# A change to a kernel

A Trainium2 kernel in raw Bass. Each change is traced through the code before it is run; then its result is given, and at the end why.

## The inputs

From the reference program:

~~~python
D_MODEL = 1024
BATCH = 1
SEQ = 512
DEPTH = 2
GRID_W = 64
CTX_LEN = 256
N_EVEN = (DEPTH + 1) // 2
N_ODD = DEPTH // 2
MLA_HEADS = 8
MLA_Q_RANK = 384
MLA_KV_RANK = 256
MLA_NOPE = 64
MLA_ROPE = 32
MLA_V = 64
MLA_QK = MLA_NOPE + MLA_ROPE
GQA_HEADS = 8
GQA_KV_HEADS = 2
GQA_DIM = 64
EVEN_SPLITS = (MLA_Q_RANK, MLA_KV_RANK, MLA_ROPE, GQA_HEADS * GQA_DIM,
               GQA_KV_HEADS * GQA_DIM, GQA_KV_HEADS * GQA_DIM)
EVEN_IN = sum(EVEN_SPLITS)
EVEN_MIX = MLA_HEADS * MLA_V + GQA_HEADS * GQA_DIM
MLSTM_HEADS = 8
MLSTM_QK = 64
MLSTM_V = 128
MLSTM_CONV = 3
MLSTM_CHUNK = 64
ODD_SPLITS = (2 * MLSTM_HEADS * MLSTM_QK, MLSTM_HEADS * MLSTM_V, MLSTM_HEADS * MLSTM_V, 4 * MLSTM_HEADS)
ODD_IN = sum(ODD_SPLITS)
D_FF = 2816
FFN_CONV = 3
Q_BLOCK = 128
ROPE_THETA = 10000.0
EPS = 1e-6
CHUNK = 64
N_A_LAYERS = DEPTH // 2
N_B_LAYERS = DEPTH - N_A_LAYERS
D_RNN = D_MODEL
N_LRU_BLOCKS = 8
LRU_BLOCK = D_RNN // N_LRU_BLOCKS
CONV_WIDTH = 4
LRU_C = 8.0
N_HEADS = 8
def setup_inputs(seed=0):
    out = dict(first_inputs(seed))
    for name, value in second_inputs(seed + 1).items():
        if name != "x":
            out[name + "_2"] = value
    return out
def setup_inputs(seed=0):
    import zlib
    import numpy as np
    out = dict(_drawn_inputs(seed))
    spreads = {}
    factors = {'norm1_g': 3.262,
     'ffn_conv_b': 7.068,
     'mla_qa_g': 8.0,
     'mla_kva_g': 7.062,
     'mla_q_g': 8.0,
     'mla_k_g': 8.0,
     'gqa_q_g': 8.0,
     'gqa_k_g': 8.0,
     'ml_conv_b': 7.579,
     'ml_out_g': 2.991,
     'ffn1_norm_2': 4.966,
     'ffn2_norm_2': 5.804,
     'mix_norm_2': 3.497,
     'rec_b_a_2': 8.0,
     'rec_b_x_2': 8.0,
     'kv_norm_2': 4.44,
     'k_norm_2': 8.0,
     'q_norm_2': 8.0,
     'lambda_q1_2': 6.787,
     'lambda_q2_2': 12.041,
     'sub_norm_2': 131.707}
    for name, (base, spread) in spreads.items():
        noise = np.random.default_rng([zlib.crc32(name.encode()), seed]).standard_normal(out[name].shape)
        drawn = base * np.exp(spread * noise) if base else spread * noise
        out[name] = __import__('jax').numpy.asarray(drawn.astype(out[name].dtype))
    for name, factor in factors.items():
        out[name] = (out[name] * factor).astype(out[name].dtype)
    return out
~~~

## The kernel

This version passes the check below. Parts that the changes do not touch are left out, as marked.

~~~python
from contextlib import ExitStack
import numpy as np
import concourse.bass as bass
from concourse import mybir
F32 = mybir.dt.float32
F32R = mybir.dt.float32r
ALU = mybir.AluOpType
ACT = mybir.ActivationFunctionType
AX = mybir.AxisListType
P = 128
D = 1024
KT = 8
NL = 512
# ... lines 14 to 23 left out
def vec_columns():
    at, n = {}, 0
    for name, k in [
# ... lines 27 to 30 left out
        ("ffn1_norm_2", 16), ("ffn2_norm_2", 16), ("mix_norm_2", 16), ("rec_conv_w_2", 32),
# ... lines 32 to 38 left out
VEC_AT, NVEC = vec_columns()
def weight_chunks():
    down = [1024] * 16 + [768] * 8
    return {
        "ada0": [1024] * 48, "ada1": [1024] * 48,
        "up0": [1024] * 44, "down0": down, "up1": [1024] * 44, "down1": down,
        "att_in": [1024] * 12, "qb": [1152 // 2] * 4, "kb": [1024], "vb": [1024], "att_out": [1024] * 8,
        "ml_g": [1024], "ml_qk": [1024] * 8, "ml_v": [1024] * 8, "ml_o": [1024] * 8, "ml_out": [1024] * 8,
        "s_up10": [1024] * 44, "s_down10": down, "s_up20": [1024] * 44, "s_down20": down,
        "s_up11": [1024] * 44, "s_down11": down, "s_up21": [1024] * 44, "s_down21": down,
        "rec_in": [1024] * 16, "rec_g": [1024] * 2, "rec_out": [1024] * 8,
        "wk": [1024] * 8, "wv": [1024] * 8, "wq": [1024] * 8, "wo": [1024] * 8,
# ... lines 51 to 61 left out
class Engine:
    def __init__(self, e, sem, serial=False):
        self.e, self.sem, self.n, self.seen, self.serial = e, sem, 0, {}, serial
    def wait(self, *tokens):
        for t in tokens:
            if t is None:
                continue
            if isinstance(t, list):
                self.wait(*t)
                continue
            sem, value, key = t
            if self.seen.get(key, 0) < value:
                self.seen[key] = value
                self.e.wait_ge(sem, value)
    def done(self, ins):
        self.n += 1
        ins.then_inc(self.sem, 1)
        token = (self.sem, self.n, id(self))
# ... lines 80 to 84 left out
        self.ap, self.free = ap, []
# ... lines 86 to 97 left out
def split_plan():
    order = []
    def whole(name):
        order.extend((name, i) for i in range(len(CHUNKS[name])))
    def feed(up, down):
        at = 0
        for g, (a, b) in enumerate(GROUPS):
            upto = min(b + 1, FT)
            order.extend((up, i) for i in range(2 * at, 2 * upto))
            at = upto
            order.extend((down, 8 * g + m) for m in range(8))
    whole("att_in")
    whole("att_out")
    feed("up0", "down0")
    for name in ("ml_g", "ml_qk", "ml_v", "ml_o", "ml_out"):
        whole(name)
    feed("up1", "down1")
    feed("s_up10", "s_down10")
    whole("rec_in")
    whole("rec_out")
    feed("s_up20", "s_down20")
    whole("wk")
    whole("wv")
    feed("s_up11", "s_down11")
    whole("wq")
    whole("wo")
    feed("s_up21", "s_down21")
    return order
def build(nc, xT, ctxT, vecs, consts, weights, outT, stop=99):
    with ExitStack() as ctx:
        names = [0]
        def alloc(scope, *shape, dt=F32):
            names[0] += 1
            return scope.enter_context(nc.sbuf_tensor(f"t{names[0]}", [P, *shape], dt))
        def alloc_pair(scope, *shape):
            return Pair(alloc(scope, *shape, dt=F32R), alloc(scope, *shape, dt=F32R))
        def sem(name):
            return ctx.enter_context(nc.semaphore(name))
        PE = Engine(nc.tensor, sem("s_pe"))
        VE = Engine(nc.vector, sem("s_ve"))
# ... lines 138 to 147 stand in the diff
        MOD = alloc(ctx, 2, 48, 2)
        GS = alloc(ctx, 2, 2, 8, 2)
        CS = alloc(ctx, 8, 2)
        RS = alloc(ctx, NT)
        MN = alloc(ctx, 8, 8)
        CONST = alloc(ctx, 384)
# ... lines 154 to 166 left out
        raw_sem = [sem(f"s_w{i}") for i in range(RING)]
# ... lines 168 to 216 left out
        def fetch(dst, src, *tokens):
            s = sem(f"s_l{nload[0]}")
# ... lines 219 to 235 left out
        for e in (PE, VE, SC, GP):
            e.wait(t_const, t_vec)
        state = {"x": [t_x] * KT, "xc": [t_xc] * KT}
        def mm_group(out, pairs_, deps):
            PE.wait(*deps)
# ... lines 241 to 253 left out
        t_mod = {}
        def ada_chunk(layer, i):
            s, tl = load(f"ada{layer}", i)
            b = bank()
            w = s.ap.rearrange("p (k n) -> p k n", k=8)
            tm = mm_group(b.ap[:, 0:2], [(w[:, k, :], CS[:, k, :]) for k in range(8)], [tl, t_cs, b.free])
            s.free = [tm]
            VE.wait(tm)
            o = VEC_AT["ada_b"][0] + 48 * layer + i
            t = VE.done(ve.tensor_scalar(MOD[:, layer, i, :], b.ap[:, 0:2], VEC[:, o:o + 1], None, ALU.add))
            b.free = [t]
            part = i // 8
            t_mod[(layer, part)] = t
            if i % 8 == 7 and part in (1, 4):
                which = 0 if part == 1 else 1
                g = VEC_AT[("norm1_g", "norm2_g")[which]][0] + 8 * layer
                VE.wait(t)
                for c in range(2):
                    t = VE.done(ve.scalar_tensor_tensor(
                        out=GS[:, layer, which, :, c], in0=MOD[:, layer, 8 * part:8 * part + 8, c], scalar=1.0,
                        in1=VEC[:, g:g + 8], op0=ALU.add, op1=ALU.mult))
                t_mod[(layer, part)] = t
        def mod(layer, part, m, c):
            return MOD[:, layer, part * 8 + m, c:c + 1]
        side = []
        def run_side(n=1):
            for _ in range(n):
                if side:
                    side.pop(0)()
# ... lines 283 to 286 left out
        def rstd_of(b, rows, n, count, eps, out, tb, deps=()):
            s = tmp.take()
            SC.wait(tb, s.free)
            t = SC.done(sc.activation(s.ap[rows, 0:n], b.ap[rows, 0:n], ACT.Sqrt, bias=eps_ap(eps)[rows, :],
                                      scale=1.0 / count))
            b.free = [t]
            VE.wait(t, *deps)
# ... lines 294 to 296 left out
        rs_free = {}
        def norm(src, dst, n, tok, nk, count, gain, shift, dst_free, rs_off, deps=()):
# ... lines 299 to 308 left out
            tr = rstd_of(b, slice(0, P), n, count, EPS, rs, tb, [rs_free.get(rs_off)])
            out = []
            VE.wait(tr, dst_free, *deps)
            SC.wait(dst_free, *deps)
            for k in range(nk):
                VE.wait(tok[k])
                if not isinstance(dst, Pair):
                    t = VE.done(ve.scalar_tensor_tensor(out=dst[:, k, :], in0=src[:, k, :], scalar=gain(k), in1=rs,
                                                        op0=ALU.mult, op1=ALU.mult))
                    rs_free[rs_off] = t
# ... lines 319 to 325 left out
                rs_free[rs_off] = t
# ... lines 327 to 340 left out
        def norm_main(H, HC, gain_of, shift_of, deps, free):
            r = [norm(X, H, NL, state["x"], 8, D, gain_of(0), shift_of and shift_of(0), free, 0, deps)]
            if HC is not None:
                r.append(norm(XC, HC, NC, state["xc"], 8, D, gain_of(1), shift_of and shift_of(1), free, NL, deps))
            return r
        def second_gain(name, first=0):
            return lambda c: (lambda k: vec(name, first + k))
        def residual(m, seg, b, tb, scale):
            x, key = ((X, "x"), (XC, "xc"))[seg]
            VE.wait(tb, state[key][m])
            t = VE.done(ve.scalar_tensor_tensor(out=x[:, m, :], in0=b.ap[:, 0:x.shape[2]], scalar=scale,
# ... lines 352 to 367 stand in the diff
                    b = bank()
                    PE.wait(t_w, b.free)
                    h, _, n = streams[si]
                    for k in range(KT):
                        PE.wait(t_h[si][k])
                        ins = mm_pair(b.ap[:, 0:n], [(w[:, k, :], h[:, k, :])], k == 0, k == KT - 1)
                    return b, PE.done(ins)
                def up_tile(j):
                    run_side(2)
                    places = []
                    for i in (2 * j, 2 * j + 1):
                        s, t_w = load_pair(up, i)
# ... lines 380 to 382 left out
                    for si, (_, hid, n) in enumerate(streams):
# ... lines 384 to 386 left out
                        if conv is None:
# ... lines 388 to 390 left out
                        else:
                            o = VEC_AT["ffn_conv_w"][0] + 66 * conv + j
                            ob = VEC_AT["ffn_conv_b"][0] + 22 * conv + j
                            SC.wait(t_gate, a.free)
                            t_mid = SC.done(sc.activation(av, gv, ACT.Identity, bias=VEC[:, ob:ob + 1],
                                                          scale=VEC[:, o + 22:o + 23]))
# ... lines 397 to 420 left out
                def down_tile(g, m):
                    k0, k1 = GROUPS[g]
                    s, t_w = load_pair(down, 8 * g + m)
# ... lines 424 to 426 left out
                    for si, (_, hid, n) in enumerate(streams):
# ... lines 428 to 434 left out
                        VE.wait(scale_dep)
                        residual(m, si, b, t_sum, scale(m, si))
# ... lines 437 to 439 left out
                for g, (k0, k1) in enumerate(GROUPS):
                    upto = min(k1 + 1, FT)
                    for j in range(at, upto):
                        up_tile(j)
                    at = upto
# ... lines 445 to 450 stand in the diff
                w = Pair(s.ap.hi.rearrange("p (k n) -> p k n", k=8), s.ap.lo.rearrange("p (k n) -> p k n", k=8))
                PE.wait(tl, tok)
                for si, mix in enumerate(mixes):
                    n = (NL, NC)[si]
                    b = bank()
                    PE.wait(b.free)
                    t = PE.done(mm_pair(b.ap[:, 0:n], [(w[:, k, :], mix[:, k, :]) for k in range(8)], True, True))
# ... lines 458 to 463 stand in the diff
            for si, (h, n, th) in enumerate(streams):
                b = bank()
                PE.wait(tl, th, b.free)
                t = PE.done(mm_pair(b.ap[:, 0:n], [(w[:, k, :], h[:, k, :]) for k in range(8)], True, True))
                s.free = [t]
# ... lines 469 to 520 left out
        def softmax_unit(q, k, nk, scale, causal, v, deps, t_v, prot, trot, finish):
            u = {}
            def scores():
                sb_ = score_banks.take()
                u["b"] = sb_
                PE.wait(deps, sb_[0].free)
                if nk <= 512:
                    u["t"] = PE.done(pe.matmul(sb_[0].ap[:, 0:nk], q, k[:, 0:nk], start=True, stop=True))
                else:
                    PE.wait(sb_[1].free)
                    half = nk // 2
                    pe.matmul(sb_[0].ap[:, 0:half], q, k[:, 0:half], start=True, stop=True)
                    u["t"] = PE.done(pe.matmul(sb_[1].ap[:, 0:half], q, k[:, half:nk], start=True, stop=True))
            def weights_():
# ... lines 535 to 549 left out
                t = VE.done(ve.tensor_scalar(m.ap[:, 1:2], m.ap[:, 0:1], -scale, None, ALU.mult))
                SC.wait(t)
                if causal:
                    GP.wait(p.free)
                    tz = GP.done(gp.memset(p.ap[0:64, nk - 64:nk], 0.0))
                    sc.activation(p.ap[0:64, 0:nk - 64], b0.ap[0:64, 0:nk - 64], ACT.Exp, bias=m.ap[0:64, 1:2],
                                  scale=scale, accum_out=m.ap[0:64, 2:3])
                    t = SC.done(sc.activation(p.ap[64:128, 0:nk], b0.ap[64:128, 0:nk], ACT.Exp,
                                              bias=m.ap[64:128, 1:2], scale=scale, accum_out=m.ap[64:128, 2:3]))
                    b0.free = [t]
                    t = [t, tz]
                elif nk <= 512:
                    t = SC.done(sc.activation(p.ap[:, 0:nk], b0.ap[:, 0:nk], ACT.Exp, bias=m.ap[:, 1:2], scale=scale,
                                              accum_out=m.ap[:, 2:3]))
                    b0.free = [t]
                else:
                    t = SC.done(sc.activation(p.ap[:, 0:nk].rearrange("p (a n) -> p a n", a=2),
                                              ps[:, i0:i0 + 2, 0:nk // 2], ACT.Exp, bias=m.ap[:, 1:2], scale=scale,
# ... lines 568 to 576 left out
            def values():
                b = value_banks.take()
                n = nk // 128
                PE.wait(u["to"], b.free, t_v)
# ... lines 581 to 607 left out
        def even_mixer():
            layer = 0
            with ExitStack() as base:
# ... lines 611 to 622 left out
                t_c, t_g = [], []
                spans = ((NC, NL), (0, NC))
                with ExitStack() as scope:
                    H = alloc_pair(scope, KT, NL)
                    HC = alloc_pair(scope, KT, NC)
                    RG = alloc(scope, 1024)
                    t_rg = fetch(RG[:, :], const("rope_g"))
                    th = norm_main(H, HC, lambda c: (lambda k: GS[:, layer, 0, k, c:c + 1]),
                                   lambda c: (lambda k: mod(layer, 0, k, c)), [t_mod[(0, 0)], t_mod[(0, 1)]], [])
# ... lines 632 to 641 left out
                    for i in range(5):
                        use, toks = keep(C[:, i, :])
                        project("att_in", i, streams, use)
                        run_side(3)
# ... lines 646 to 648 left out
                    def pair_heads(i, g, dsts):
                        def use(si, b, tb):
# ... lines 651 to 661 left out
                            if si == 1:
# ... lines 663 to 668 left out
                                t_g[i][1] = t
# ... lines 670 to 688 left out
                            t_g[i][0] = t
                        return use
                    whole = slice(0, P)
                    for i in range(4):
                        t_g.append([None, None])
# ... lines 694 to 696 left out
                        run_side(3)
                    t_g.append([None, None])
# ... lines 699 to 707 left out
                    for tb in range(6):
                        src, c = (HC, tb) if tb < 2 else (H, tb - 2)
                        b = bank()
                        PE.wait(tl, b.free)
                        t = PE.done(mm_pair(b.ap[:, 0:128],
                                            [(src[:, k, c * 128:(c + 1) * 128], w[:, k, :]) for k in range(8)],
                                            True, True))
# ... lines 715 to 720 stand in the diff
                    for si, (off, n) in enumerate(spans):
                        v = C[:, a0:a1, off:off + n]
                        r = norm(v, v, n, [t_c[k][si] for k in range(a0, a1)], a1 - a0, 128 * (a1 - a0),
                                 lambda k: vec(name, k), None, [], NL * si)
                        for k in range(a0, a1):
                            t_cn[k][si] = r[k - a0]
                with ExitStack() as scope:
                    QL = alloc(scope, 8, NL)
                    QC = alloc(scope, 8, NC)
# ... lines 730 to 736 stand in the diff
                        s = tmp.take()
                        SC.wait(tb, s.free)
                        t = SC.done(sc.activation(s.ap[0:96, 0:n], src, ACT.Square))
                        b2 = bank()
                        tq = mm_group(b2.ap[0:96, 0:n], [(ones[0:96, 0:96], s.ap[0:96, 0:n])], [t, b2.free])
                        s.free = [tq]
# ... lines 743 to 764 left out
                    t_q = [[None] * 2 for _ in range(8)]
                    t_k = [[None] * 2 for _ in range(8)]
# ... lines 767 to 771 left out
                    for h in range(8):
                        for si, (off, n) in enumerate(spans):
# ... lines 774 to 777 left out
                            GP.wait(t_kr, free)
                            tg = GP.done(gp.tensor_copy(K[64:96, h, off:off + n], KR[64:96, off:off + n]))
# ... lines 780 to 783 left out
                            t_k[h][si] = mla_head(dst, [t, tg], n, dst, gk, si == 0, lambda t: None)
                    for c in range(4):
                        s, tl = load("qb", c)
                        w = s.ap[:, 0:576].rearrange("p (h k n) -> p h k n", h=2, k=3)
                        for h2 in range(2):
                            h = 2 * c + h2
                            for si, (off, n) in enumerate(spans):
# ... lines 791 to 797 left out
                                t_q[h][si] = mla_head(b.ap[0:96, 0:n], tb, n, (QL, QC)[si][0:96, h, :], gq, si == 0,
# ... lines 799 to 801 left out
                    for tb in range(6):
# ... lines 803 to 808 left out
                        t_v = SC.done(sc.activation(V[:, tb, :], b.ap, ACT.Copy))
                        b.free = [t_v]
# ... lines 811 to 823 left out
                    for h in range(8):
                        for si, nk in ((0, NT), (1, NC)):
                            for qb in range((4, 2)[si]):
                                q = (QL, QC)[si][0:96, h, qb * 128:(qb + 1) * 128]
                                tb = qb + (2 if si == 0 else 0)
                                units.append(softmax_unit(
                                    q, K[0:96, h, 0:nk], nk, 96.0 ** -0.5, False,
                                    lambda kb, h=h: V[:, kb, 64 * h:64 * h + 64], [t_q[h][si], t_k[h]], t_v,
                                    prot, trot, finish_in(MT[:, tb, 64 * h:64 * h + 64])))
                    for h in range(8):
                        rows = slice(64 * (h % 2), 64 * (h % 2) + 64)
                        g = h // 4
                        for si, nk in ((0, NT), (1, NC)):
                            for qb in range((4, 2)[si]):
                                tb = qb + (2 if si == 0 else 0)
                                units.append(softmax_unit(
                                    GR[rows, h // 2, tb * 128:(tb + 1) * 128], KG[rows, g, 0:nk], nk, 0.125, False,
                                    lambda kb, g=g: VG[:, kb, 64 * g:64 * g + 64], [t_g[h // 2], t_g[4]], t_vg,
                                    prot, trot, finish_in(MT[:, tb, 512 + 64 * h:576 + 64 * h])))
                    run_side(99)
                    run_units(units)
# ... lines 845 to 857 stand in the diff
                QQ = alloc(base, 4, NL)
                V = alloc(base, 6, 1024)
                O = alloc(base, 8, NL)
                G = alloc(base, NT)
# ... lines 862 to 875 stand in the diff
                    def gate(si, b, t):
                        off, n = spans[si]
                        SC.wait(t)
                        t = SC.done(sc.activation(GATE[:, off:off + n], b.ap[:, 0:n], ACT.Identity,
                                                  bias=vec("ml_gate_b")))
# ... lines 881 to 893 left out
                    wt = [rs_free.get(0), rs_free.get(NL)]
                    for d in range(2):
# ... lines 896 to 898 left out
                        t = SC.done(sc.activation(a, F[rows, :], ACT.Abs))
                        SC.wait(t)
                        t = SC.done(sc.activation(a, a, ACT.Exp, scale=-1.0))
                        SC.wait(t)
                        t = SC.done(sc.activation(a, a, ACT.Ln, bias=1.0))
# ... lines 904 to 909 stand in the diff
                        o = o8.ap[rows, :]
                        t = VE.done(ve.memset(o, 1.0))
                        VE.wait(t)
                        f0, f1 = F[rows, 0:NC], F[rows, NC:NT]
                        g1, mm = G[rows, NC:NT], M[rows, :]
# ... lines 915 to 927 left out
                        t = VE.done(ve.tensor_scalar(mx, mx, 0.0, None, ALU.max))
                        VE.wait(t)
                        t = VE.done(ve.tensor_tensor_scan(mm, g1, g1, mx, ALU.max, ALU.max))
                        VE.wait(t)
                        t = VE.done(ve.tensor_tensor(F[rows, NC:NT], F[rows, NC:NT], M[rows, :], ALU.add))
# ... lines 933 to 939 stand in the diff
                        b = bank()
                        PE.wait(t_dir, b.free)
                        for q in range(4):
                            for w_, src in ((0, M[rows, q * 128:(q + 1) * 128]),
                                            (1, F[rows, NC + q * 128:NC + (q + 1) * 128])):
# ... lines 945 to 953 left out
                    wo = VEC_AT["ml_conv_w"][0]
                    bo = VEC_AT["ml_conv_b"][0]
                    for m in range(8):
                        ts = []
                        def conv(si, b, t, m=m, ts=ts):
# ... lines 959 to 962 left out
                            t = SC.done(sc.activation(dst, gv, ACT.Identity, bias=VEC[:, bo + m:bo + m + 1],
                                                      scale=VEC[:, wo + 8 + m:wo + 9 + m]))
                            VE.wait(t)
                            t = VE.done(ve.scalar_tensor_tensor(out=dst[:, 1:n], in0=gv[:, 0:n - 1],
                                                                scalar=VEC[:, wo + m:wo + m + 1], in1=dst[:, 1:n],
                                                                op0=ALU.mult, op1=ALU.add))
                            VE.wait(t)
                            t = VE.done(ve.scalar_tensor_tensor(out=dst[:, 0:n - 1], in0=gv[:, 1:n],
                                                                scalar=VEC[:, wo + 16 + m:wo + 17 + m],
# ... lines 972 to 975 left out
                        project("ml_qk", m, streams[0:1] if m < 4 else streams, conv)
                        t_qk.append(ts)
                    t_v = []
                    def keep_v(c, tb, b, t):
# ... lines 980 to 982 left out
                        t_v.append(t)
# ... lines 984 to 987 left out
                    t_o = []
                    for m in range(8):
                        def gate_o(si, b, t, m=m):
# ... lines 991 to 993 left out
                            t_o.append(t)
                        project("ml_o", m, streams[0:1], gate_o)
                with ExitStack() as scope:
                    HT = alloc(scope, 4, 1024)
                    with ExitStack() as inner:
                        CM = alloc(inner, 1280)
                        GB = alloc(inner, 2, 2, NT)
                        MG = alloc(inner, 2, 2, NL)
# ... lines 1002 to 1009 stand in the diff
                        masks = [CM[:, 0:128], CM[:, 128:256]]
                        selm = CM[:, 256:1280].rearrange("p (h n) -> p h n", h=8)
                        gb_free = [[], []]
                        t_gb = {}
                        def spread(h):
# ... lines 1015 to 1033 left out
                        def unit(h, q, d):
# ... lines 1035 to 1095 left out
                            def values():
                                b = value_banks.take()
                                PE.wait(u["to"], b.free, t_v)
# ... lines 1099 to 1113 left out
                                t_ht[key]["h"] = t
                                b.free = [t]
                                u["m"].free = [t]
                                if d == 1:
                                    t_ht[key]["ss"] = square_sum(dst, 8 * q + h, t)
                            return dict(scores=scores, weights=weights_, turn=turn_, values=values)
# ... lines 1120 to 1128 stand in the diff
                        t = VE.done(ve.scalar_tensor_tensor(out=s.ap, in0=b.ap, scalar=vec("ml_out_g", k),
                                                            in1=O[:, k, :], op0=ALU.mult, op1=ALU.mult))
# ... lines 1131 to 1137 stand in the diff
            t = SC.done(sc.activation(s.ap[:, 0:128], v, ACT.Square, accum_out=SM[:, 32 + col:33 + col]))
            s.free = [t]
            return t
        def scale_rows(HT, count, eps, toks):
            c = SM[:, 32:64]
            SC.wait(toks)
            t = SC.done(sc.activation(c, c, ACT.Sqrt, bias=eps_ap(eps), scale=1.0 / count))
# ... lines 1145 to 1149 left out
            for q in range(4):
                for h in range(8):
                    v = HT[:, q, h * 128:(h + 1) * 128]
                    r = SM[:, 32 + 8 * q + h:33 + 8 * q + h]
                    if h % 2:
                        out.append(VE.done(ve.tensor_scalar(v, v, r, None, ALU.mult)))
# ... lines 1156 to 1169 stand in the diff
                with ExitStack() as scope:
                    H = alloc_pair(scope, KT, NL)
                    th = norm_main(H, None, second_gain("mix_norm_2"), None, [], free)[0]
                    for m in range(16):
                        def use(si, b, t, m=m):
                            SC.wait(t)
# ... lines 1176 to 1182 left out
                            t = SC.done(sc.activation(r, b.ap, ACT.Identity, bias=VEC[:, bo + m:bo + m + 1],
                                                      scale=VEC[:, wo + 24 + m:wo + 25 + m]))
                            for q in range(3):
                                sh = 3 - q
                                VE.wait(t)
                                t = VE.done(ve.scalar_tensor_tensor(out=r[:, sh:NL], in0=b.ap[:, 0:NL - sh],
                                                                    scalar=VEC[:, wo + 8 * q + m:wo + 8 * q + m + 1],
                                                                    in1=r[:, sh:NL], op0=ALU.mult, op1=ALU.add))
                            b.free = [t]
                            t_rec.append(t)
                        project("rec_in", m, [(H, NL, th)], use)
# ... lines 1194 to 1200 stand in the diff
                def step(ins):
                    t = VE.done(ins)
                    VE.wait(t)
                    return t
                VE.wait(t)
                step(ve.tensor_scalar(u, z, 2.0, None, ALU.add))
# ... lines 1207 to 1236 left out
                t_a, t_m2 = [], []
                for m in range(8):
                    SC.wait(t_ri[m])
                    tT = SC.done(sc.activation(MU[:, m, :], AA[:, m, :], ACT.Tanh, scale=acc[:, m:m + 1]))
                    t_a.append(SC.done(sc.activation(AA[:, m, :], AA[:, m, :], ACT.Exp, scale=u[:, m:m + 1])))
# ... lines 1242 to 1244 left out
                    step(ve.tensor_scalar(q.ap, MU[:, m, :], 1.0, None, ALU.add))
                    step(ve.reciprocal(q.ap, q.ap))
                    t = VE.done(ve.scalar_tensor_tensor(out=MU[:, m, :], in0=MU[:, m, :], scalar=2.0, in1=q.ap,
                                                        op0=ALU.mult, op1=ALU.mult))
                    q.free = [t]
# ... lines 1250 to 1257 stand in the diff
                        GP.wait(t_ri[m], t_rec[m])
                        tg = GP.done(gp.tensor_tensor(BX[:, m, :], BX[:, m, :], REC[:, m, :], ALU.mult))
                        VE.wait(tq, tg)
                        t = VE.done(ve.tensor_tensor(BX[:, m, :], BX[:, m, :], MU[:, m, :], ALU.mult))
                        VE.wait(t, t_a[m])
                        t = VE.done(ve.tensor_tensor_scan(REC[:, m, :], AA[:, m, :], BX[:, m, :], 0.0, ALU.mult,
                                                          ALU.add))
# ... lines 1265 to 1271 stand in the diff
            SC.wait(tb, s.free)
            t = SC.done(sc.activation(s.ap, b.ap, ACT.Square))
            b2 = bank()
            tq = mm_group(b2.ap, [(bones, s.ap)], [t, b2.free])
            s.free = [tq]
# ... lines 1277 to 1293 left out
            t = VE.done(ve.tensor_tensor(dst, q.ap, u.ap, ALU.add))
            q.free = [t]
            u.free = [t]
            return t
        def rope2(scope, free):
# ... lines 1299 to 1308 stand in the diff
                for h in range(8):
                    def use(si, b, t, h=h):
                        t_k[h] = qk_tile(b, t, vec("k_norm_2"), KS[:, h, :], R2, rot2, t_r2)
                    project("wk", h, [(H, NL, th)], use)
                t_v = []
                def keep_v(c, tb, b, t):
                    SC.wait(t)
                    t = SC.done(sc.activation(VS[:, tb, 512 * c:512 * c + 512], b.ap, ACT.Copy))
                    b.free = [t]
# ... lines 1318 to 1324 stand in the diff
                LM = SM[:, 64:72]
                cols = [VEC_AT[x][0] for x in ("lambda_q1_2", "lambda_q2_2", "lambda_k1_2", "lambda_k2_2")]
                t = VE.done(ve.tensor_tensor(LM[0:64, 0:2], VEC[0:64, cols[0]:cols[0] + 2],
                                             VEC[0:64, cols[2]:cols[2] + 2], ALU.mult))
                b = bank()
# ... lines 1330 to 1337 left out
                t2 = VE.done(ve.tensor_scalar(LM[:, 5:6], vec("q_norm_2"), 0.125, None, ALU.mult))
                t3 = VE.done(ve.tensor_scalar(LM[:, 6:7], vec("sub_norm_2"), 1.0 - LAMBDA_INIT, None, ALU.mult))
                VE.wait(t, t2, t3)
                SC.wait(t3)
                neg_lam, q_gain, o_gain = LM[:, 4:5], LM[:, 5:6], LM[:, 6:7]
# ... lines 1343 to 1349 stand in the diff
                        def use(si, b, t, h=h):
                            t_q[h] = qk_tile(b, t, q_gain, Q[:, h, :], R2, rot2, t_r2)
                        project("wq", h, [(H, NL, th)], use)
                t_ht = {}
# ... lines 1354 to 1363 stand in the diff
                            if comp == 0:
                                t = VE.done(ve.tensor_scalar(dst, b.ap[:, 0:128], m[:, 3:4], None, ALU.mult))
                                t_ht[(h, q)] = t
                                b.free = [t]
                                slot.free = [t]
# ... lines 1369 to 1378 left out
                    for h in range(8):
                        for q in range(4):
                            for comp in range(2):
                                rows = slice(64 * comp, 64 * comp + 64)
                                units.append(softmax_unit(
                                    Q[rows, h, q * 128:(q + 1) * 128], KS[rows, h, :], 128 * (q + 1), 1.0, True,
                                    lambda kb, h=h: VS[:, kb, h * 128:(h + 1) * 128], [t_q[h], shared["k"][h]],
                                    shared["v"], prot, trot, finish_in(h, q, comp)))
# ... lines 1387 to 1395 stand in the diff
                    t1 = SC.done(sc.activation(hi, b.ap, ACT.Copy, scale=o_gain))
                    VE.wait(t1)
                    t2 = VE.done(ve.scalar_tensor_tensor(out=lo, in0=b.ap, scalar=o_gain, in1=hi.bitcast(F32),
                                                         op0=ALU.mult, op1=ALU.subtract))
# ... lines 1400 to 1441 stand in the diff
            sp_wait(state["x"][m])
            nc.sync.dma_start(out[:, m, :], X[:, m, :]).then_inc(s_out, 16)
        nc.sync.wait_ge(s_out, 16 * KT)
def _columns(w, n):
    k = w.shape[0] // P
    return w.reshape(k, P, w.shape[1] // n, n).transpose(2, 1, 0, 3)
# ... lines 1448 to 1454 left out
def _layout(i):
    w = {}
    for l in range(2):
        w[f"ada{l}"] = _columns(i["ada_w"][l], 128)
        w[f"up{l}"] = _up(i["ffn_w_up"][l][:, :2816], i["ffn_w_up"][l][:, 2816:])
        w[f"down{l}"] = _down(i["ffn_w_down"][l])
        for f in (1, 2):
            w[f"s_up{f}{l}"] = _up(i[f"ffn{f}_w_gate_2"][l], i[f"ffn{f}_w_up_2"][l])
            w[f"s_down{f}{l}"] = _down(i[f"ffn{f}_w_down_2"][l])
# ... lines 1464 to 1471 left out
    w["att_out"] = _columns(i["att_w_out"][0], 128)
# ... lines 1473 to 1479 left out
    w["ml_out"] = _columns(i["ml_w_out"][0], 128)
    w["rec_in"] = _columns(i["rec_w_in_2"][0], 128)
    w["rec_g"] = np.stack([i["rec_w_a_2"][0], i["rec_w_x_2"][0]]).transpose(0, 2, 1, 3)
    w["rec_out"] = _columns(i["rec_w_out_2"][0], 128)
# ... lines 1484 to 1486 left out
    w["wo"] = _columns(i["attn_w_o_2"][0], 128)
# ... lines 1488 to 1512 left out
def _constants():
# ... lines 1514 to 1529 left out
    def half(d):
# ... lines 1531 to 1540 left out
    put("rot_2", np.kron(np.eye(2), half(64)))
# ... lines 1542 to 1585 left out
~~~

## The check

Each version is built for the chip and then run in the instruction-level simulator with its race detector on. The run must end, and the outputs must be finite and agree with the reference within bounds. A version can fail by a data race, a semaphore race, a deadlock, NaN or inf, wrong values, a read of memory that it has not written, or a refusal by the build. The simulator fills memory that was never written with NaN and refuses most reads of bytes that still belong to an earlier tile.

## Change 1, to the kernel above

~~~diff
--- before.py
+++ after.py
@@ -138,10 +138,6 @@
         SC = Engine(nc.scalar, sem("s_sc"))
         GP = Engine(nc.gpsimd, sem("s_gp"), serial=True)
         pe, ve, sc, gp = PE.e, VE.e, SC.e, GP.e
-        def last(engine):
-            return (engine.sem, engine.n, id(engine))
-        def fence():
-            return [last(e) for e in (PE, VE, SC, GP)]
         X = alloc(ctx, KT, NL)
         XC = alloc(ctx, KT, NC)
         VEC = alloc(ctx, NVEC)
@@ -352,16 +348,14 @@
                                                 in1=x[:, m, :], op0=ALU.mult, op1=ALU.add))
             b.free = [t]
             state[key][m] = t
-        def ffn(up, down, with_ctx, gain_of, shift_of, deps, conv, scale, scale_dep):
+        def ffn(up, down, after, with_ctx, gain_of, shift_of, deps, conv, scale, scale_dep):
             with ExitStack() as scope:
                 h0, hid0 = alloc_pair(scope, KT, NL), alloc_pair(scope, HID, NL)
                 streams = [(h0, hid0, NL)]
                 if with_ctx:
                     h1, hid1 = alloc_pair(scope, KT, NC), alloc_pair(scope, HID, NC)
                     streams.append((h1, hid1, NC))
-                t_phase = fence()
-                t_h = norm_main(h0, h1 if with_ctx else None, gain_of, shift_of, deps, t_phase)
-                SC.wait(t_phase)
+                t_h = norm_main(h0, h1 if with_ctx else None, gain_of, shift_of, deps, after)
                 t_hidden = [[], []]
                 t_group = []
                 def product(si, w, t_w):
@@ -445,6 +439,7 @@
                     for m in range(8):
                         t_down = down_tile(g, m)
                     t_group.append(t_down)
+            return t_down
         def project_out(name, mixes, tok, scale, scale_dep):
             for m in range(8):
                 s, tl = load_pair(name, m)
@@ -458,6 +453,7 @@
                     VE.wait(scale_dep)
                     residual(m, si, b, t, scale(m, si))
                 s.free = [t]
+            return t
         def project(name, i, streams, use):
             s, tl = load_pair(name, i)
             w = Pair(s.ap.hi.rearrange("p (k n) -> p k n", k=8), s.ap.lo.rearrange("p (k n) -> p k n", k=8))
@@ -715,6 +711,7 @@
                         s.free = [t]
                         SC.wait(t)
                         t_vg = SC.done(sc.activation(VG[:, tb, :], b.ap[:, 0:128], ACT.Copy))
+                        t_last_h = t
                         b.free = [t_vg]
                 t_cn = [[None] * 2 for _ in range(5)]
                 for a0, a1, name in ((0, 3, "mla_qa_g"), (3, 5, "mla_kva_g")):
@@ -730,7 +727,7 @@
                     K = alloc(scope, 8, NT)
                     V = alloc(scope, 6, 512)
                     RM = alloc(scope, 1024)
-                    free = fence()
+                    free = [t_last_h, t_g[4][0]]
                     t_rm = fetch(RM[:, :], const("rope_m"), free)
                     VE.wait(free)
                     def mla_head(src, tb, n, dst, g, rope, on_free):
@@ -845,13 +842,10 @@
                 with ExitStack() as scope:
                     M = alloc_pair(scope, KT, NL)
                     MC = alloc_pair(scope, KT, NC)
-                    free = fence()
-                    SC.wait(free)
-                    VE.wait(free)
                     t = turn_mix(lambda tb: MT[:, tb, :], [2, 3, 4, 5], M, t_mix)
                     t += turn_mix(lambda tb: MT[:, tb, :], [0, 1], MC, t_mix)
-                    project_out("att_out", [M, MC], t, lambda m, si: mod(0, 2, m, si), t_mod[(0, 2)])
-        def odd_mixer():
+                    return project_out("att_out", [M, MC], t, lambda m, si: mod(0, 2, m, si), t_mod[(0, 2)])
+        def odd_mixer(free):
             layer = 1
             with ExitStack() as base:
                 KK = alloc(base, 4, NT)
@@ -862,14 +856,12 @@
                 F = alloc(base, NT)
                 M = alloc(base, NL)
                 COL = alloc(base, 2, 2, 4, 8)
-                free = fence()
                 with ExitStack() as scope:
                     H = alloc_pair(scope, KT, NL)
                     HC = alloc_pair(scope, KT, NC)
                     GATE = alloc(scope, NT)
                     th = norm_main(H, HC, lambda c: (lambda k: GS[:, layer, 0, k, c:c + 1]),
                                    lambda c: (lambda k: mod(layer, 0, k, c)), [t_mod[(1, 0)], t_mod[(1, 1)]], free)
-                    GP.wait(free)
                     streams = [(H, NL, th[0]), (HC, NC, th[1])]
                     spans = ((NC, NL), (0, NC))
                     t_gate = []
@@ -904,6 +896,7 @@
                         VE.wait(t, t_gf[d][0], t_gf[d][1])
                         t = VE.done(ve.scalar_tensor_tensor(out=F[rows, :], in0=F[rows, :], scalar=0.0, in1=a,
                                                             op0=ALU.min, op1=ALU.subtract))
+                        rs_free[0] = rs_free[NL] = t
                         VE.wait(t)
                         o8 = tmp.take()
                         VE.wait(o8.free)
@@ -933,7 +926,6 @@
                         t2 = VE.done(ve.tensor_scalar(M[rows, :], M[rows, :], -1.0, None, ALU.mult))
                         SC.wait(t)
                         t = SC.done(sc.activation(F[rows, NC:NT], F[rows, NC:NT], ACT.Exp, scale=-1.0))
-                        rs_free[0] = rs_free[NL] = last(VE)
                         t_dir.append([t, t2])
                     for d in range(2):
                         rows = slice(32 * d, 32 * d + 8)
@@ -1002,8 +994,7 @@
                         prot = Rotor([Slot(alloc(inner, NT)[:, :]) for _ in range(3)])
                         drot = Rotor([Slot(alloc(inner, NT)[:, :]) for _ in range(2)])
                         trot = Rotor([Slot(alloc(inner, NT)[:, :]) for _ in range(2)])
-                        free = fence()
-                        SC.wait(free)
+                        free = t_o[-1]
                         VE.wait(free)
                         co = CONST_AT["mask_f"][0]
                         t_cm = fetch(CM[:, :], consts[:, co:co + 1280], free)
@@ -1120,9 +1111,6 @@
                         run_units([unit(h, q, d) for h in range(8) for q in range(4) for d in range(2)])
                     toks = scale_rows(HT, 128.0, EPS, [x["ss"] for x in t_ht.values()])
                     MX = alloc_pair(scope, KT, NL)
-                    free = fence()
-                    SC.wait(free)
-                    VE.wait(free)
                     def use(k, b, n, t):
                         s = tmp.take()
                         VE.wait(t, s.free, t_o[k])
@@ -1131,7 +1119,7 @@
                         b.free = [t]
                         return pair_from(s, s.ap, MX.hi[:, k, :], MX.lo[:, k, :], t)
                     t = turn_mix(lambda tb: HT[:, tb, :], [0, 1, 2, 3], None, toks, use)
-                    project_out("ml_out", [MX], t, lambda m, si: mod(1, 2, m, 0), t_mod[(1, 2)])
+                    return project_out("ml_out", [MX], t, lambda m, si: mod(1, 2, m, 0), t_mod[(1, 2)])
         def square_sum(v, col, t):
             s = tmp.take()
             SC.wait(t, s.free)
@@ -1156,14 +1144,13 @@
                     else:
                         out.append(SC.done(sc.activation(v, v, ACT.Copy, scale=r)))
             return out
-        def recurrent():
+        def recurrent(free):
             with ExitStack() as base:
                 GATE = alloc(base, 8, NL)
                 REC = alloc(base, 8, NL)
                 BX = alloc(base, 8, NL)
                 AA = alloc(base, 8, NL)
                 MU = alloc(base, 8, NL)
-                free = fence()
                 wo = VEC_AT["rec_conv_w_2"][0]
                 bo = VEC_AT["rec_conv_b_2"][0]
                 t_gate, t_rec = [], []
@@ -1194,7 +1181,6 @@
                 lo = VEC_AT["rec_lambda_2"][0]
                 lam = VEC[:, lo:lo + 8]
                 z, u, v, acc = SM[:, 32:40], SM[:, 40:48], SM[:, 48:56], SM[:, 56:64]
-                VE.wait(fence())
                 t = SC.done(sc.activation(z, lam, ACT.Abs))
                 SC.wait(t)
                 t = SC.done(sc.activation(z, z, ACT.Exp, scale=-1.0))
@@ -1250,8 +1236,6 @@
                     t_m2.append(t)
                 with ExitStack() as scope:
                     MX = alloc_pair(scope, KT, NL)
-                    free = fence()
-                    SC.wait(free)
                     t_out = []
                     for m in range(8):
                         tq = SC.done(sc.activation(MU[:, m, :], MU[:, m, :], ACT.Sqrt))
@@ -1265,7 +1249,7 @@
                         VE.wait(t, t_gate[m])
                         t = VE.done(ve.tensor_tensor(GATE[:, m, :], GATE[:, m, :], REC[:, m, :], ALU.mult))
                         t_out.append(pair_from(Slot(None), GATE[:, m, :], MX.hi[:, m, :], MX.lo[:, m, :], t))
-                    project_out("rec_out", [MX], t_out, lambda m, si: 1.0, None)
+                    return project_out("rec_out", [MX], t_out, lambda m, si: 1.0, None)
         shared = {}
         def qk_tile(b, tb, gain, dst, R2, rot2, t_r2):
             s = tmp.take()
@@ -1299,10 +1283,9 @@
             R2 = alloc(scope, 1024)
             rot = alloc(scope, 128)
             return R2, rot[:, :], [fetch(R2[:, :], const("rope_2"), free), fetch(rot[:, :], const("rot_2"), free)]
-        def shared_kv(KS, VS):
+        def shared_kv(KS, VS, free):
             with ExitStack() as scope:
                 H = alloc_pair(scope, KT, NL)
-                free = fence()
                 R2, rot2, t_r2 = rope2(scope, free)
                 th = norm_main(H, None, second_gain("kv_norm_2"), None, [], free)[0]
                 t_k = [None] * 8
@@ -1318,7 +1301,8 @@
                     t_v.append(t)
                 token_rows("wv", 2, [lambda k, tb=tb: H[:, k, tb * 128:(tb + 1) * 128] for tb in range(4)], keep_v)
                 shared.update(k=t_k, v=t_v)
-        def diff_attention(KS, VS):
+                return [t_v[-1], t_k[7]]
+        def diff_attention(KS, VS, free):
             with ExitStack() as base:
                 Q = alloc(base, 8, NL)
                 HT = alloc(base, 4, 1024)
@@ -1343,7 +1327,6 @@
                 t_q = [None] * 8
                 with ExitStack() as scope:
                     H = alloc_pair(scope, KT, NL)
-                    free = fence()
                     R2, rot2, t_r2 = rope2(scope, free)
                     th = norm_main(H, None, second_gain("mix_norm_2", 8), None, [], free)[0]
                     for h in range(8):
@@ -1354,10 +1337,9 @@
                 with ExitStack() as scope:
                     prot = Rotor([Slot(alloc(scope, NL)[:, :]) for _ in range(3)])
                     trot = Rotor([Slot(alloc(scope, NT)[:, :]) for _ in range(3)])
-                    free = fence()
-                    VE.wait(free)
-                    SC.wait(free)
-                    GP.wait(free)
+                    VE.wait(t_q[7])
+                    SC.wait(t_q[7])
+                    GP.wait(t_q[7])
                     def finish_in(h, q, comp):
                         dst = HT[:, q, h * 128:(h + 1) * 128]
                         def finish(b, m, slot):
@@ -1387,9 +1369,6 @@
                     run_units(units)
                 toks = scale_rows(HT, 128.0, SUB_EPS, list(t_ht.values()))
                 MX = alloc_pair(base, KT, NL)
-                free = fence()
-                SC.wait(free)
-                VE.wait(free)
                 def use(k, b, n, t):
                     hi, lo = MX.hi[:, k, :], MX.lo[:, k, :]
                     SC.wait(t)
@@ -1400,42 +1379,31 @@
                     b.free = [t2]
                     return t2
                 t = turn_mix(lambda tb: HT[:, tb, :], [0, 1, 2, 3], None, toks, use)
-                project_out("wo", [MX], t, lambda m, si: 1.0, None)
+                return project_out("wo", [MX], t, lambda m, si: 1.0, None)
         for i in range(16):
             ada_chunk(0, i)
         side.extend([lambda i=i: ada_chunk(0, i) for i in range(16, 48)])
-        even_mixer()
-        if stop > 1:
-            side.extend([lambda i=i: ada_chunk(1, i) for i in range(48)])
-            ffn("up0", "down0", True, lambda c: (lambda k: GS[:, 0, 1, k, c:c + 1]),
-                lambda c: (lambda k: mod(0, 3, k, c)), [t_mod[(0, 3)], t_mod[(0, 4)]],
-                0, lambda m, si: mod(0, 5, m, si), t_mod[(0, 5)])
-            run_side(99)
-        if stop > 2:
-            odd_mixer()
-        if stop > 3:
-            ffn("up1", "down1", False, lambda c: (lambda k: GS[:, 1, 1, k, c:c + 1]),
-                lambda c: (lambda k: mod(1, 3, k, c)), [t_mod[(1, 3)], t_mod[(1, 4)]],
-                1, lambda m, si: mod(1, 5, m, si), t_mod[(1, 5)])
+        after = even_mixer()
+        side.extend([lambda i=i: ada_chunk(1, i) for i in range(48)])
+        after = ffn("up0", "down0", after, True, lambda c: (lambda k: GS[:, 0, 1, k, c:c + 1]),
+                    lambda c: (lambda k: mod(0, 3, k, c)), [t_mod[(0, 3)], t_mod[(0, 4)]],
+                    0, lambda m, si: mod(0, 5, m, si), t_mod[(0, 5)])
+        run_side(99)
+        after = odd_mixer(after)
+        after = ffn("up1", "down1", after, False, lambda c: (lambda k: GS[:, 1, 1, k, c:c + 1]),
+                    lambda c: (lambda k: mod(1, 3, k, c)), [t_mod[(1, 3)], t_mod[(1, 4)]],
+                    1, lambda m, si: mod(1, 5, m, si), t_mod[(1, 5)])
         half = lambda m, si: 0.5
-        if stop > 4:
-            ffn("s_up10", "s_down10", False, second_gain("ffn1_norm_2"), None, [], None, half, None)
-        if stop > 5:
-            recurrent()
-        if stop > 6:
-            ffn("s_up20", "s_down20", False, second_gain("ffn2_norm_2"), None, [], None, half, None)
-        if stop > 7:
-            with ExitStack() as kept:
-                KS = alloc(kept, 8, NL)
-                VS = alloc(kept, 4, 1024)
-                VE.wait(fence())
-                SC.wait(fence())
-                shared_kv(KS, VS)
-                ffn("s_up11", "s_down11", False, second_gain("ffn1_norm_2", 8), None, [], None, half, None)
-                if stop > 8:
-                    diff_attention(KS, VS)
-        if stop > 9:
-            ffn("s_up21", "s_down21", False, second_gain("ffn2_norm_2", 8), None, [], None, half, None)
+        after = ffn("s_up10", "s_down10", after, False, second_gain("ffn1_norm_2"), None, [], None, half, None)
+        after = recurrent(after)
+        after = ffn("s_up20", "s_down20", after, False, second_gain("ffn2_norm_2"), None, [], None, half, None)
+        with ExitStack() as kept:
+            KS = alloc(kept, 8, NL)
+            VS = alloc(kept, 4, 1024)
+            after = shared_kv(KS, VS, after)
+            after = ffn("s_up11", "s_down11", after, False, second_gain("ffn1_norm_2", 8), None, [], None, half, None)
+            after = diff_attention(KS, VS, after)
+        ffn("s_up21", "s_down21", after, False, second_gain("ffn2_norm_2", 8), None, [], None, half, None)
         s_out = sem("s_out")
         out = outT.rearrange("(k p) t -> p k t", p=P)
         for m in range(KT):
~~~

### Trace

1. Hunks in order.
 - `last` and `fence` go.
 - `ffn` takes `after` as `dst_free`, loses `SC.wait(t_phase)` and returns `t_down`.
 - `project_out` returns `t`.
 - Even mixer: `t_last_h = t`; `free = [t_last_h, t_g[4][0]]` guards QL, QC, K, V, RM. The waits before M/MC go.
 - Odd mixer: takes `free`, loses `GP.wait(free)`, sets `rs_free` earlier, uses `free = t_o[-1]` for the inner buffers, and loses the waits before MX.
 - `recurrent`: `free` comes in; `VE.wait(fence())` before the SM columns and the wait before MX go.
 - `shared_kv` and `diff_attention`: `free` comes in; `t_q[7]` guards prot/trot; the MX waits go.
 - The driver chains `after` and drops `stop`.

2. Token shape. `Engine.wait` recurses only into lists and treats a tuple as one token. `project_out` returns a PE tuple, `shared_kv` a list, and `norm` calls `VE.wait(tr, dst_free, *deps)` and `SC.wait(dst_free, *deps)`; both forms are legal. `fetch` now gets a bare tuple. Its body is left out, but `Engine.wait` takes a bare tuple as one token, so tuples are a supported form.

3. Does `after` cover SC in `ffn`, where `SC.wait(t_phase)` went? `norm` itself issues `SC.wait(dst_free, *deps)` and `VE.wait(tr, dst_free, ...)` before the k loop, so both writers of h0/h1 are guarded. hid0 is written only after a product, and the product does `PE.wait(t_h[si][k])`, which follows those writes.

4. Is one PE token enough for `after`? The Trainium skill's TensorE page says matmuls start and complete in program order. The last matmul of `att_out` (m=7, si=1) therefore follows every earlier PE read of K, QL, V, prot and M. SC and VE writes to those buffers were awaited by the PE reads. `project_out` has `t` from `PE.done` for the last si, and `residual` does not rebind it. For `ffn`, the return line of `down_tile` is left out; `t_sum` is the token passed to `residual`, and `t_down` already goes into `t_group`.

5. Even mixer, second scope. In words per partition, H is 2*8*512 = 8192, HC 4096, RG 1024: 0..8192, 8192..12288, 12288..13312. The new tiles are QL 0..4096, QC ..6144, K ..12288, V ..15360, RM ..16384. QL, QC and K cover H and HC, which `t_last_h` protects: `t = PE.done(...)` for tb=5 is the last reader. RG is overlaid by V. RG's last rope user is the key head, main stream, whose token is `t_g[4][0]`; the context branch stores `t_g[i][1]` separately.

6. V is written by SC, which has no printed wait on `free`. Is RG still read then? V's matmul reads C after the `mla_kva_g` norm, whose VE instructions come after the rope, and VE also takes `VE.wait(free)`. SC waits for that matmul before the copy. K's rope rows go through `GP.wait(t_kr, free)`. RM's fetch carries `free`. Order holds through PE.

7. M and MC overlay QL, QC, K. `turn_mix` first transposes MT on PE after `t_mix`; its evacuations wait on PE. Those transposes follow every PE read of the attention units in PE order. The contents of `t_mix` are left out, but its role as the dependency for MT is unchanged.

8. Odd mixer start. H and HC take `free` in `norm`. GATE, KK, QQ, V, O are written after projections that read H, hence after `free`. What of GP without its wait? The gate lines 881 to 893 are left out; the printed `t_gf` tokens come from data in GATE, which SC writes after a projection. A GP write with no input cannot be confirmed from the printed lines.

9. `rs_free[0] = rs_free[NL] = t`. The token is the VE `scalar_tensor_tensor` that reads `a`, after Abs, Exp and Ln on SC. The SC passes over `a` precede it through `VE.wait(t, ...)`. For d=1 the value is overwritten by a later VE count, which covers d=0. Printed lines after it use o8, F, G, M, mx, not `a`.

10. Inner scope, `free = t_o[-1]`. Is SC safe without its own wait? `t_o[-1]` is the m=7 `gate_o` token. `ml_o` is the last project on H, and ml_qk and ml_v on HC came earlier in PE order. If the token is SC's own, SC has already waited for that PE group; the line that makes it is left out, but in the other printed callbacks SC waits on PE first. GATE's readers are behind `VE.wait(t, t_gf[d][0], t_gf[d][1])`, long before. VE waits explicitly and CM's fetch carries the token.

11. Odd MX overlays the inner scope. `toks` comes from `scale_rows` over every "ss", each made for d=1 after VE wrote HT from PE values. The transposes follow in PE order, and `use` does `VE.wait(t, s.free, t_o[k])` before `pair_from`. Masks, drot and trot had been consumed by then.

12. `recurrent`, SM[:,32:64]. Old readers are the scalings in `scale_rows`, on VE for odd h and SC for even h. Their tokens `out` feed `turn_mix`, then `ml_out`, then two ffns, on which both SC and VE have since waited. SC's Abs to z is therefore after all reads, and VE's u follows `VE.wait(t)`.

13. Its MX overlays H. The first write, m=0, follows SC's `SC.wait(t)` in `use` at m=15, the last `rec_in` group, and VE's taps on that bank. Both engines have thus seen every read of H end.

14. KS and VS: KS is written by VE at the end of `qk_tile` and VS by SC, each after a wait on a projection of H, so after `free`. R2 and rot fetches carry `free`. The return `[t_v[-1], t_k[7]]` covers the last wv matmul and the last R2 reader; rot is read by PE earlier.

15. `diff_attention`: prot and trot overlay H. `t_q[7]` is the final VE add for h=7, after its rotation matmul and the wq group. VE, SC and GP all wait for it, so `gp.memset` of the causal tile is covered. MX comes after the transposes, and `use` has `SC.wait(t)` then `VE.wait(t1)`. The last ffn takes the PE token of `wo`, after the final reads of KS and VS.

16. Weighing: every removed fence has a replacement token or a chain through PE. The riskiest new access is V over RG in the even mixer, closed by `VE.wait(free)` and the norm-to-matmul chain. The remaining doubt is an unseen GP write early in the odd mixer, which would show as a data race. The forecast is a pass.

Verdict before the run: it passes the check (chance of passing: 80 in 100).

### Result

The version failed with a data race.

~~~text
RaceCondition: Single-core race (core 0)
READ(t82) without proper synchronization with prior op WRITE(t82) which is DVE instruction #2226, but this READ is only synchronized with DVE instructions through #2223.
Prior Instruction I-21400 : DVE TensorScalarPtr wait:S[s_ve]>=2225 out=[dt.float32@t82_set:[[4096, 128], [1, 512]]] in=[dt.float32@t82_set:[[4096, 128], [1, 512]], 2, dt.float32@t11_set+512:[[2048, 128], [1, 512]]] op0=AluOpType.mult reverse0=False op1=AluOpType.mult reverse1=False apply_transpose=False is_tensor_scalar_addr=False is_scalar_tensor_tensor=True is_tensor_tensor_scan=False negate_second_output=False  update:S[s_ve]++1
Current Instruction I-21471 : ACT Activation out=[dt.float32@t82_set:[[4096, 128], [1, 512]]] in=[dt.float32@t82_set:[[4096, 128], [1, 512]], 0, 1, 0] func=ActivationFunctionType.Sqrt  update:S[s_sc]++1
~~~

## Trying a fix

The message names DVE write #2226 to t82, with two mult operations, a scalar 2 and a wait for `s_ve` 2225. That is `out=MU[:, m, :]` at m=0: the reciprocal before it is 2225. The unsynchronized ACT read is the `ACT.Sqrt` over the same `MU[:, 0, :]`, ordered with DVE only through #2223. The first loop saves each write's token in `t_m2`, but no printed line waits on it. SC got the order from `free = fence()` and `SC.wait(free)` before `t_out = []`; the change removed both. Step 13 checked only reuse of H by MX, not this data dependence. A repair must order each square root after the MU write of its own m. `SC.wait(t_m2[m])` at the reader does so without restoring the fence. The other printed sites from `recurrent` onward show no such lost edge.

~~~diff
--- before.py
+++ after.py
@@ -1239,4 +1239,5 @@
                     t_out = []
                     for m in range(8):
+                        SC.wait(t_m2[m])
                         tq = SC.done(sc.activation(MU[:, m, :], MU[:, m, :], ACT.Sqrt))
                         GP.wait(t_ri[m], t_rec[m])
~~~

Each square root now follows the DVE token of the write it reads. All eight writes are issued in the earlier loop and none depends on a square root, so the wait adds no cycle and no space. The risk is a second removed fence that hid a data edge in a left-out line, in the recurrent output, `shared_kv` or `diff_attention`. The printed tokens there cover the reuse of buffers, which makes a pass likely. Chance of passing: 82 in 100.

The patched version passed the check.

The run confirms that each Sqrt is now ordered after the MU write it reads; the patched version was not run on a chip. It cures the fault and keeps every fence removed, giving up only the unordered start of ACT's Sqrt, which was never valid. The run also bears out the forecast that no second lost edge shows. That none of the eight MU writes depends on a Sqrt rests partly on left-out lines of the first loop.

## Why change 1 failed

The deciding rule is the Trainium skill's: engines run in parallel and order only through semaphores. Before the change the fence, placed where MX is allocated, carried VE's newest count, so it covered every MU write as well as the reuse of H.

A chip could be harmed too: with no wait between them, ACT could take the root of a half-finished MU and overwrite it, or be overwritten by VE.

The trace in hindsight. Step 13 looked at the removed `SC.wait(free)` only as a guard for MX over H: "Both engines have thus seen every read of H end." That part stands: the printed `SC.wait(t)` supports ACT, and VE follows through the taps. The step did not list the other instructions which that wait had ordered, and the next ACT instruction reads MU, last written by VE. `t_m2.append(t)` was printed, and no printed line of the failing version waits on `t_m2`. That unused list, beside an in-place ACT read, showed the gap.

Step 16's "every removed fence has a replacement token or a chain through PE" is false for this place: from the VE write of MU to the Sqrt no PE instruction is printed. The patched version supplies the token that was missing.

To carry over. When a change removes an all-engine fence that was placed for buffer reuse, check each instruction after it on the engines that waited for data produced before it; a token list that is appended to and no longer or never waited on may mark a dependency which the fence carried.
